# A change to a kernel

A Trainium2 kernel in raw Bass. Each change is traced through the code before it is run; then its result is given, and at the end why.

## The inputs

From the reference program:

~~~python
D_MODEL = 2048
BATCH = 1
SEQ = 512
DEPTH = 1
NORM_EPS = 1e-6
SSD_D_INNER = D_MODEL
SSD_HEAD_DIM = 64
SSD_N_HEADS = SSD_D_INNER // SSD_HEAD_DIM
SSD_D_STATE = 128
SSD_N_GROUPS = 8
SSD_CONV_WIDTH = 4
SSD_CONV_DIM = SSD_D_INNER + 2 * SSD_N_GROUPS * SSD_D_STATE
SSD_CHUNK = 128
HG_D = D_MODEL
HG_N_HEADS = 16
HG_K_DIM = HG_D // HG_N_HEADS
HG_V_DIM = HG_D // HG_N_HEADS
HG_KEY_TOTAL = HG_N_HEADS * HG_K_DIM
HG_VAL_TOTAL = HG_N_HEADS * HG_V_DIM
HG_CHUNK = 64
PEER_HEADS = 8
PEER_N_KEYS = 128
PEER_N_EXPERTS = PEER_N_KEYS * PEER_N_KEYS
PEER_TOPK = 16
PEER_D_QUERY = 256
PEER_D_HALF = PEER_D_QUERY // 2
PEER_TOKEN_BLOCK = 128
IN_SIZES = (SSD_D_INNER, SSD_CONV_DIM, SSD_N_HEADS, HG_KEY_TOTAL, HG_KEY_TOTAL, HG_VAL_TOTAL, HG_D, D_MODEL, D_MODEL)
IN_DIM = SSD_D_INNER + SSD_CONV_DIM + SSD_N_HEADS + 2 * HG_KEY_TOTAL + HG_VAL_TOTAL + HG_D + 2 * D_MODEL
kernel_name = 'hybrid_ssd_hgrn2_peer_block'
_drawn_inputs = setup_inputs
def setup_inputs(seed: int = 0) -> dict:
    key = jax.random.key(seed)
    ks = jax.random.split(key, 24)
    f32 = jnp.float32
    nrm = lambda k, shp, sc: jax.random.normal(k, shp, f32) * sc
    dt0 = jnp.exp(jax.random.uniform(ks[5], (DEPTH, SSD_N_HEADS), f32, np.log(1e-3), np.log(1e-1)))
    return {
        'x': jax.random.normal(ks[0], (BATCH, SEQ, D_MODEL), f32),
        'norm_mix_w': 1.0 + nrm(ks[1], (DEPTH, D_MODEL), 0.02),
        'w_in': nrm(ks[2], (DEPTH, D_MODEL, IN_DIM), D_MODEL ** -0.5),
        'ssd_conv_w': nrm(ks[3], (DEPTH, SSD_CONV_WIDTH, SSD_CONV_DIM), SSD_CONV_WIDTH ** -0.5),
        'ssd_conv_b': nrm(ks[4], (DEPTH, SSD_CONV_DIM), 0.02),
        'ssd_dt_bias': dt0 + jnp.log(-jnp.expm1(-dt0)),
        'ssd_a_log': jnp.log(jax.random.uniform(ks[6], (DEPTH, SSD_N_HEADS), f32, 1.0, 16.0)),
        'ssd_d': 1.0 + nrm(ks[7], (DEPTH, SSD_N_HEADS), 0.1),
        'ssd_norm_w': 1.0 + nrm(ks[8], (DEPTH, SSD_D_INNER), 0.02),
        'hg_lb': nrm(ks[9], (DEPTH + 1, HG_KEY_TOTAL), 0.1),
        'hg_norm_w': 1.0 + nrm(ks[10], (DEPTH, HG_V_DIM), 0.02),
        'w_ssd_br': nrm(ks[11], (DEPTH, SSD_D_INNER, D_MODEL), SSD_D_INNER ** -0.5),
        'w_hg_br': nrm(ks[12], (DEPTH, HG_D, D_MODEL), HG_D ** -0.5),
        'w_out': nrm(ks[13], (DEPTH, D_MODEL, D_MODEL), D_MODEL ** -0.5),
        'norm_ffn_w': 1.0 + nrm(ks[14], (DEPTH, D_MODEL), 0.02),
        'peer_w_q': nrm(ks[15], (DEPTH, D_MODEL, PEER_HEADS * PEER_D_QUERY), D_MODEL ** -0.5),
        'peer_sub_keys': nrm(ks[16], (DEPTH, PEER_HEADS, 2, PEER_N_KEYS, PEER_D_HALF), PEER_D_HALF ** -0.5),
        'peer_u': nrm(ks[17], (DEPTH, PEER_N_EXPERTS, D_MODEL), D_MODEL ** -0.5),
        'peer_v': nrm(ks[18], (DEPTH, PEER_N_EXPERTS, D_MODEL), PEER_HEADS ** -0.5),
        'final_norm_w': 1.0 + nrm(ks[19], (D_MODEL,), 0.02),
    }
def setup_inputs(seed=0):
    import zlib
    import numpy as np
    out = dict(_drawn_inputs(seed))
    spreads = {}
    factors = {'ssd_norm_w': 31.002,
     'hg_lb': 5.271,
     'hg_norm_w': 44.831,
     'final_norm_w': 24.684,
     'norm_ffn_w': 16.513}
    for name, (base, spread) in spreads.items():
        noise = np.random.default_rng([zlib.crc32(name.encode()), seed]).standard_normal(out[name].shape)
        drawn = base * np.exp(spread * noise) if base else spread * noise
        out[name] = __import__('jax').numpy.asarray(drawn.astype(out[name].dtype))
    for name, factor in factors.items():
        out[name] = (out[name] * factor).astype(out[name].dtype)
    return out
~~~

## The kernel

This version passes the check below. Parts that the changes do not touch are left out, as marked.

~~~python
from contextlib import ExitStack, contextmanager
import numpy as np
import concourse.bass as bass
from concourse import mybir
F32 = mybir.dt.float32
F32R = mybir.dt.float32r
U32 = mybir.dt.uint32
ALU = mybir.AluOpType
ACT = mybir.ActivationFunctionType
AX_X = mybir.AxisListType.X
EXP_LN_SET = "natural_log_exp_and_others"
EXP_TANH_SET = "exp_and_others"
P = 128
T = 512
D = 2048
KT = D // P
CH = 128
NC = T // CH
# ... lines 19 to 26 left out
HG_TILES = 4
LEVELS = 7
HALVES = [CH >> (l + 1) for l in range(LEVELS)]
PEER_HEADS = 8
KEYS = 128
TOPK = 16
GT = 32
HK = PEER_HEADS * TOPK
# ... lines 35 to 40 stand in the diff
LATE = KT - EARLY
LAG = 2
DT_FROM = 4
ts = bass.ts
ds = bass.ds
def one(ap):
    return ap.rearrange("a p n -> (a p) n")
def one_of(ap, k):
    return ap[:, ds(k, 1)].rearrange("p a n -> p (a n)")
class Chain:
    def __init__(self, engine, done):
        self.engine, self.done = engine, done
        self.start, self.at, self.per, self.turn = 0, 0, 0, 0
    def after(self, ins):
        self.at += 1
        ins.then_inc(self.done, 1)
        self.engine.wait_ge(self.done, self.turn * self.per + (self.start + self.at))
# ... lines 58 to 66 left out
        def sem(name):
            made.append(ctx.enter_context(nc.semaphore(f"{stage}_{name}")))
            return made[-1]
# ... lines 70 to 75 left out
class Weights:
    def __init__(self, nc, ctx):
        with nc.sbuf_tensor("gate_table", [P, 2 * KEYS * GT], F32, side="right") as table:
# ... lines 79 to 95 stand in the diff
        sem = lambda n: ctx.enter_context(nc.semaphore(f"ring_{n}"))
        self.raw, self.high, self.low = sb("raw", F32), sb("high", F32R), sb("low", F32R)
        self.landed = [sem("landed0"), sem("landed1")]
        self.high_ready, self.low_ready, self.used = sem("high_ready"), sem("low_ready"), sem("used")
        self.base = 0
def load_tile(sp, ring, slot, tile, n):
# ... lines 102 to 105 left out
    sp.dma_start(into, tile).then_inc(ring.landed[slot], 16)
def half_pair(tiles, first, half):
    return tiles[first, :, half * (D // 2):(half + 1) * (D // 2)].rearrange("a p d -> p a d")
def load_ahead(sp, ring, tiles, following):
    if following is not None:
        for s in range(2):
            load_tile(sp, ring, s, following[s], tiles + s)
def split_high(nc, act, ring, slot, n, pair):
    act.wait_ge(ring.landed[slot], 16 * pair + (8 * ring.base + 16))
# ... lines 115 to 143 left out
def start_stage(nc, dram, ring, x, shared, eps, rstd):
    with ExitStack() as ctx:
        sem = ctx.enter_context(semaphores(nc, "start"))
        squares = ctx.enter_context(nc.sbuf_tensor("start_squares", [P, KT, T], F32))
        mean = ctx.enter_context(nc.psum_tensor("start_mean", [P, T], F32))
        landed = [sem(f"landed{q}") for q in range(4)]
# ... lines 150 to 154 left out
        def _(sp):
            for q in range(4):
                sl = slice(q * QUARTER, (q + 1) * QUARTER)
                sp.dma_start(x[:, sl], dram["x_t"][:, sl]).then_inc(landed[q], 16)
                if q == 0:
                    sp.dma_start(shared["ones"][:], dram["ones"]).then_inc(ones_landed, 16)
            for s in range(2):
                sp.dma_start(ring.raw[:, s], dram["w_ssd"][s]).then_inc(ring.landed[s], 16)
# ... lines 163 to 167 left out
        def _(act):
            nc.scalar.preload_act_table_set(EXP_LN_SET)
            for q in range(4):
                act.wait_ge(landed[q], 16)
# ... lines 172 to 175 left out
            nc.scalar.activation(rstd, mean[:], ACT.Ln, bias=eps[:], scale=1.0 / D).then_inc(logged, 1)
# ... lines 177 to 189 left out
        def _(dve):
            nc.vector.memset(eps[:], EPS).then_inc(eps_ready, 1)
            for q in range(4):
# ... lines 193 to 195 left out
                nc.vector.tensor_tensor(squares[:, first], squares[:, first], squares[:, second],
                                        ALU.add).then_inc(paired, 1)
            dve.wait_ge(ring.landed[0], 16)
# ... lines 199 to 202 left out
def ssd_stage(nc, dram, ring, h, const, streams, norm_mix_w, in_rstd, y_out, gates_out, following):
    G = SSD_GROUPS
    with ExitStack() as ctx:
        sb = lambda n, s, dt=F32: ctx.enter_context(nc.sbuf_tensor(f"sb_ssd_{n}", s, dt))
        ps = lambda n, s: ctx.enter_context(nc.psum_tensor(f"ssd_{n}", s, F32))
        sem = ctx.enter_context(semaphores(nc, "ssd"))
# ... lines 209 to 282 left out
        def _(sp):
# ... lines 284 to 288 left out
            def store(f):
                sp.wait_ge(y_ready, f + 1)
                for t in range(2):
                    sp.dma_start(one(y_out[ds(2 * f + t, 1)]), y_norm[:, t]).then_inc(y_stored, 16)
# ... lines 293 to 302 left out
                load_tile(sp, ring, i % 2, dram["w_mix_s"][2 * (LATE + i)], G * SSD_TILES + i)
# ... lines 304 to 396 left out
        def _(pe):
# ... lines 398 to 423 left out
            def turn(dst, src, done):
# ... lines 425 to 427 left out
                last.then_inc(done, 1)
# ... lines 429 to 516 left out
        def _(dve):
# ... lines 518 to 534 left out
            def time_steps():
# ... lines 536 to 542 left out
                v.tensor_scalar(dtw[:], dte[:], 1.0, None, ALU.add).then_inc(dt_ln, 1)
# ... lines 544 to 568 left out
            def sigmoid(u, s):
                dve.wait_ge(tanh_done, SSD_TILES * u + s + 1)
                v.tensor_scalar(sig[:, s], half_tanh[:, s % 2], 1.0, 0.5, ALU.add, ALU.mult).then_inc(sig_done, 1)
# ... lines 572 to 586 left out
            def next_state(p, c):
# ... lines 588 to 591 left out
                else:
                    chain.after(v.tensor_tensor(state[:], state[:],
                                                chunk_dec[:].unsqueeze(2).to_broadcast([P, HPG, HD]), ALU.mult))
                    v.tensor_tensor(state[:], state[:], new, ALU.add).then_inc(state_ready, 1)
# ... lines 596 to 675 left out
                body(u, True, True, True)
            chain.leave(G - 2)
# ... lines 678 to 684 stand in the diff
        sb = lambda n, s, dt=F32: ctx.enter_context(nc.sbuf_tensor(f"sb_hg_{n}", s, dt))
        ps = lambda n, s: ctx.enter_context(nc.psum_tensor(f"hg_{n}", s, F32))
        sem = ctx.enter_context(semaphores(nc, "hg"))
        mask = sb("mask", [P, LEVELS + 1, CH])
# ... lines 689 to 705 left out
        masked = sb("masked", [P, LEVELS + 1, CH])
        probs = sb("probs", [P, 2, CH])
# ... lines 708 to 712 left out
        ps_lev = ps("ps_lev", [P, LEVELS + 1, CH])
        ps_o = ps("ps_o", [P, T])
# ... lines 715 to 720 stand in the diff
        f_exp, q_tanh, g_tanh, f_ready, f_log, b_ready = (
            sem(n) for n in ("f_exp", "q_tanh", "g_tanh", "f_ready", "f_log", "b_ready"))
# ... lines 723 to 741 left out
        def _(sp):
            sp.dma_start(mask[:], dram["level_mask"]).then_inc(consts, 16)
            sp.dma_start(lb_in[:], dram["hg_lb"]).then_inc(consts, 16)
# ... lines 745 to 765 stand in the diff
            nc.scalar.preload_act_table_set(EXP_LN_SET)
            act.wait_ge(lb_step, 1)
            nc.scalar.activation(lb_in[:], lb_in[:], ACT.Exp).then_inc(lb_step, 1)
            def body(u, proj, comp, fin):
                p, e = u - 1, u - 2
                def next_high(s):
                    n = HG_TILES * u + s
# ... lines 773 to 780 left out
                if proj:
                    act.wait_ge(ring.used, ring.base + HG_TILES * u + 3)
# ... lines 783 to 788 left out
                    act.wait_ge(ring.used, ring.base + HG_TILES * u + 4)
# ... lines 790 to 803 left out
                if proj:
                    next_high(3)
                    act.wait_ge(ring.used, ring.base + HG_TILES * u + 6)
                    act.wait_ge(acc_read, HG_TILES * u + 4)
# ... lines 808 to 817 left out
        def _(pe):
# ... lines 819 to 843 left out
            def body(u, proj, comp, fin):
# ... lines 845 to 857 left out
                if fin:
                    pe.wait_ge(squared, e + 1)
                    nc.tensor.matmul(ps_k[:], const["ones"], o_sq[:], start=True, stop=True).then_inc(summed, 1)
                if comp:
                    pe.wait_ge(lev_ready, p + 2)
                    pe.wait_ge(acc_read, HG_TILES * p + 5)
# ... lines 864 to 888 left out
            with pe.Fori(2, H) as u:
                body(u, True, True, True)
            body(H, False, True, True)
            body(H + 1, False, False, True)
        @block.vector
        def _(dve):
# ... lines 895 to 897 left out
            vec.nop().then_inc(a_read, 1)
            vec.nop().then_inc(o_weighed, 1)
# ... lines 900 to 905 stand in the diff
            chain.after(vec.tensor_tensor(lb_max[:], lb_in[:, 0], lb_in[:, 1], ALU.max))
            vec.tensor_tensor(lb_in[:], lb_in[:], lb_max[:].unsqueeze(1).to_broadcast([P, 2, KT]),
                              ALU.subtract).then_inc(lb_step, 1)
            dve.wait_ge(lb_step, 2)
            chain.after(vec.tensor_tensor(lb_max[:], lb_in[:, 0], lb_in[:, 1], ALU.add))
            chain.after(vec.reciprocal(lb_max[:], lb_max[:]))
            chain.after(vec.tensor_tensor(lb[:, 0], lb_in[:, 0], lb_max[:], ALU.mult))
            chain.after(vec.tensor_scalar(lb[:, 1], lb[:, 0], -1.0, 1.0, ALU.mult, ALU.add))
            def low(u, s):
                slot, n = s % 2, HG_TILES * u + s
# ... lines 916 to 918 left out
            def take_f(u):
                dve.wait_ge(f_exp, u + 1)
                vec.tensor_scalar(sg[:], f[:], 1.0, None, ALU.add).then_inc(acc_read, 1)
                dve.wait_ge(acc_read, HG_TILES * u + 3)
                chain.after(vec.reciprocal(sg[:], sg[:]))
                vec.tensor_scalar(f[:], sg[:], lb[:, 1, ds(u, 1)], lb[:, 0, ds(u, 1)],
                                  ALU.mult, ALU.add).then_inc(f_ready, 1)
# ... lines 926 to 934 left out
            def twice_swish(dst, src, tanh_done, value, taken):
                dve.wait_ge(tanh_done, value)
                vec.scalar_tensor_tensor(dst[:], sg[:], 1.0, src[:], ALU.add, ALU.mult).then_inc(acc_read, 1)
                dve.wait_ge(acc_read, taken)
            def take_probs(p, c):
# ... lines 940 to 944 left out
                vec.tensor_reduce(probs[:, c % 2], masked[:].rearrange("p l t -> p t l"), AX_X,
                                  ALU.add).then_inc(probs_ready, 1)
            def next_state(p, c):
# ... lines 948 to 950 left out
                else:
                    vec.scalar_tensor_tensor(state[:], state[:], k_end[:, c:c + 1], ps_state[:],
                                             ALU.mult, ALU.add).then_inc(state_ready, 1)
# ... lines 954 to 1045 left out
def mix_stage(nc, name, w, ring, h, y_src, prior, dst, following, gates=None, split=None):
    with ExitStack() as ctx:
        sb = lambda n, s, dt=F32: ctx.enter_context(nc.sbuf_tensor(f"sb_{name}_{n}", s, dt))
        ps = lambda n, s: ctx.enter_context(nc.psum_tensor(f"{name}_{n}", s, F32))
        sem = ctx.enter_context(semaphores(nc, name))
# ... lines 1051 to 1056 left out
        gate = sb("gate", [P, T])
        mixed = sb("mixed", [P, T])
        before = sb("before", [P, T])
# ... lines 1060 to 1071 left out
        def _(sp):
# ... lines 1073 to 1077 left out
            def load_prior(n):
                if prior is not None:
                    sp.dma_start(before[:], one(prior[ds(n, 1)])).then_inc(before_landed, 16)
            def store(n):
                sp.wait_ge(mixed_ready, n + 1)
                sp.dma_start(one(dst[ds(n, 1)]), mixed[:]).then_inc(stored, 16)
            def load_late(sp):
                for n in range(late, KT):
                    load_tile(sp, ring, n % 2, w[2 * n + 1], n + late)
                    sp.wait_ge(gate_ready, n + 1)
                    sp.dma_start(before[:], gates[n - late]).then_inc(before_landed, 16)
# ... lines 1089 to 1120 left out
        def _(act):
# ... lines 1122 to 1130 left out
            def mixed_high(i):
                count = min(2, KT - 1 - 2 * i)
# ... lines 1133 to 1177 left out
        def _(dve):
# ... lines 1179 to 1185 left out
            def mixed_low(i):
                count = min(2, KT - 1 - 2 * i)
# ... lines 1188 to 1191 left out
            def late_body(n):
                dve.wait_ge(before_landed, 16 * (n - late) + 16)
                dve.wait_ge(mixed_ready, n)
                nc.vector.tensor_scalar(gate[:], before[:], 1.0, 0.5, ALU.add, ALU.mult).then_inc(gate_ready, 1)
# ... lines 1196 to 1198 left out
                nc.vector.tensor_tensor(mixed[:], acc[n % 2][:], gate[:], ALU.mult).then_inc(mixed_ready, 1)
            def body(n, first, last=False):
# ... lines 1201 to 1203 left out
                nc.vector.tensor_scalar(gate[:], half_tanh[:], 1.0, 0.5, ALU.add, ALU.mult).then_inc(gate_ready, 1)
# ... lines 1205 to 1214 left out
                else:
                    chain.after(product_done)
                    dve.wait_ge(before_landed, 16 * n + 16)
                    nc.vector.tensor_tensor(mixed[:], mixed[:], before[:], ALU.add).then_inc(mixed_ready, 1)
# ... lines 1219 to 1232 left out
def out_stage(nc, dram, ring, m, x_mid, x_tok, rstd, const, following):
    with ExitStack() as ctx:
        sb = lambda n, s, dt=F32: ctx.enter_context(nc.sbuf_tensor(f"sb_out_{n}", s, dt))
        sem = ctx.enter_context(semaphores(nc, "out"))
        m_high, m_low = m
        acc = [ctx.enter_context(nc.psum_tensor(f"out_acc{i}", [P, T], F32)) for i in range(2)]
        x_landed, added = sem("x_landed"), sem("added")
# ... lines 1240 to 1249 left out
        def _(sp):
            sp.dma_start(x_mid[:], dram["x_t"]).then_inc(x_landed, 16)
            def store(n, slot):
                sp.wait_ge(turn_read, n + 3)
                sp.dma_start(x_tok[:, :, ds(P * n, P)], tok[:, slot]).then_inc(tok_stored[slot], 16)
# ... lines 1255 to 1269 left out
        def _(act):
# ... lines 1271 to 1273 left out
            def square_of(n, slot):
                act.wait_ge(added, n + 3)
# ... lines 1276 to 1298 left out
            nc.scalar.activation(rstd, mean[:], ACT.Ln, bias=const["eps"], scale=1.0 / D).then_inc(logged, 1)
# ... lines 1300 to 1303 left out
        def _(pe):
            nc.tensor.nop().then_inc(summed, 2)
            def turn(n, slot):
                pe.wait_ge(added, n + 3)
# ... lines 1308 to 1311 left out
            def project(n, slot):
                pe.wait_ge(ring.low_ready, ring.base + n + 1)
                pe.wait_ge(added, n + 1)
# ... lines 1315 to 1331 left out
        def _(dve):
            nc.vector.nop().then_inc(added, 2)
            dve.wait_ge(x_landed, 16)
            with dve.Fori(0, KT // 2) as i:
                for s in range(2):
                    dve.wait_ge(ring.used, ring.base + 2 * i + (s + 3))
                    x = x_mid[:, ds(2 * i + s, 1)].rearrange("p a t -> p (a t)")
                    nc.vector.tensor_tensor(x, x, acc[s][:], ALU.add).then_inc(added, 1)
    ring.base += KT
def gather(pool, rows, table, row_of, k, slot):
    return pool.indirect_dma_start(rows[0:OWN, slot], None, table,
                                   bass.IndirectOffsetOnAxis(ap=row_of[0:OWN, k:k + 1], axis=0))
def route_stage(nc, dram, ring, h, x, norm_w, rstd, const, scratch, row_of, weight, weights, following):
    with ExitStack() as ctx:
        sb = lambda n, s, dt=F32: ctx.enter_context(nc.sbuf_tensor(f"sb_rt_{n}", s, dt))
        ps = lambda n, s: ctx.enter_context(nc.psum_tensor(f"rt_{n}", s, F32))
        sem = ctx.enter_context(semaphores(nc, "rt"))
        HEADS = PEER_HEADS
        FIRST = 4 * HEADS
        BEFORE = 2 * HEADS
        PAIRS = (KEYS - BEFORE) // 2
# ... lines 1353 to 1360 stand in the diff
        table = weights.table[:].rearrange("p (b j t) -> p b j t", b=2, j=KEYS)
        hot1 = sb("hot1", [P, 2, GROUP, KEYS])
        hot2 = sb("hot2", [P, 2, GROUP, KEYS])
        far = sb("far", [P, GROUP, KEYS])
# ... lines 1365 to 1370 stand in the diff
        rows = x.rearrange("p (s a) t -> p s (a t)", s=SLOTS)
        dot = sb("dot", [P, SLOTS])
        dots = sb("dots", [P, HK])
        spare = weights.table[:]
        at = [0]
        def carve(*shape):
            n = int(np.prod(shape))
            at[0] += n
            assert at[0] <= 2 * KEYS * GT
            names = "abcde"[:len(shape)]
            return spare[:, at[0] - n:at[0]].rearrange(
                f"p ({' '.join(names)}) -> p {' '.join(names)}", **dict(zip(names, shape)))
        keys = carve(KT, KEYS)
        query = carve(2, T)
        score = carve(2, NC, KEYS)
        top = carve(2, NC, TOPK)
        top_at = carve(2, NC, TOPK).bitcast(U32)
        top_key = carve(2, NC, TOPK)
        pair = carve(NC, TOPK, TOPK)
        best_at = carve(NC, TOPK).bitcast(U32)
        half_at = carve(NC, TOPK).bitcast(U32)
        half_pos = carve(NC, TOPK)
        hit = pair
        best = carve(NC, PEER_HEADS, TOPK)
        total = carve(NC, PEER_HEADS)
        chosen = carve(2, NC, PEER_HEADS, TOPK)
        acc = [ps(f"acc{i}", [P, T]) for i in range(2)]
        ps_score = [ps(f"score{i}", [P, NC, KEYS]) for i in range(2)]
        ps_gate = [ps(f"gate{i}", [P, T]) for i in range(BANKS)]
        acc_read = sem("acc_read")
        score_done = sem("score_done")
# ... lines 1402 to 1407 left out
        placed = sem("placed")
        made = sem("made")
        taken = sem("taken")
# ... lines 1411 to 1416 stand in the diff
        dot_kept = sem("dot_kept")
        own_gelu = sem("own_gelu")
        v_landed, v_weighted, v_split = sem("v_landed"), sem("v_weighted"), sem("v_split")
        block = ctx.enter_context(nc.Block())
        @block.sync
        def _(sp):
            for half in range(2):
# ... lines 1424 to 1429 stand in the diff
                load_tile(sp, ring, slot, one(dram["u_tiles"][ds(key, 1)]), n)
            def store(n, key, s):
                sp.wait_ge(acc_read, n + 3)
                sp.dma_start(one(scratch["gelu"][ds(key, 1)]), gelu[:, s]).then_inc(gelu_stored[s], 16)
# ... lines 1434 to 1460 left out
            def gate_block(blk, buf):
                with sp.Fori(0, BLOCK_TURNS) as j:
                    turn(blk * BLOCK_TURNS + j + FREE_PAIRS)
                sp.wait_ge(taken, blk * (GT // GROUP) + (GT // GROUP + BANKS))
                sp.dma_start(scratch["gates"][ds(blk, 1)].rearrange("b i j t -> (b i) j t"),
                             table[:, buf]).then_inc(table_stored, 16)
            with sp.Fori(0, BLOCKS // 2) as b2:
                for buf in range(2):
                    gate_block(2 * b2 + buf, buf)
# ... lines 1470 to 1475 stand in the diff
            turn(PAIRS - 2, 1)
            load_ahead(sp, ring, FIRST + 2 * PAIRS, following)
            turn(PAIRS - 1, 0)
            for s in range(2):
                sp.wait_ge(gelu_stored[s], 16 * (KEYS // 2 + 1))
        @block.gpsimd
        def _(pool):
# ... lines 1483 to 1492 stand in the diff
            for k in range(KT):
                act.wait_ge(x_scaled, k + 1)
# ... lines 1495 to 1497 left out
            def activate(n, s, turns):
                act.wait_ge(ring.used, ring.base + n + 3)
                act.wait_ge(gelu_stored[s], 16 * turns + 16)
                nc.scalar.activation(gelu[:, s], acc[s][:, 0:REST], ACT.Gelu).then_inc(acc_read, 1)
# ... lines 1502 to 1514 left out
            for i in range(FREE_PAIRS):
                if i == EXP_AFTER:
                    act.wait_ge(exp_in, 1)
                    nc.scalar.activation(best, best, ACT.Exp).then_inc(exp_done, 1)
                pair(i)
            def ones_of(i, b):
                if b == 0:
                    act.wait_ge(placed, 1)
                act.wait_ge(ones_at, BANKS * i + b)
# ... lines 1524 to 1527 left out
                act.wait_ge(distanced, BANKS * i + (b + 1))
                act.wait_ge(made, BANKS * i + (b + 3))
                nc.scalar.activation(hot2[:, b % 2], far[:], ACT.Relu, bias=const["ones"][:, 0:1],
                                     scale=-1.0).then_inc(ones_at, 1)
            def gate_block(blk, buf):
                act.wait_ge(table_stored, 16 * blk + 16)
                with act.Fori(0, BLOCK_TURNS) as j:
                    i = blk * BLOCK_TURNS + j
                    for s in range(2):
# ... lines 1537 to 1540 left out
                        for b in range(s * BANKS // 2, (s + 1) * BANKS // 2):
                            act.wait_ge(made, BANKS * i + (b + 1 + BANKS))
                            nc.scalar.activation(
                                table[:, buf, :, ds((j * BANKS + b) * GROUP, GROUP)].rearrange("p j t -> p t j"),
                                ps_gate[b][:].rearrange("p (t j) -> p t j", t=GROUP), ACT.Copy).then_inc(taken, 1)
# ... lines 1546 to 1553 left out
            act.wait_ge(dot_kept, HK + SLOTS)
            nc.scalar.activation(dots[0:OWN], dots[0:OWN], ACT.Gelu).then_inc(own_gelu, 1)
        @block.tensor
        def _(pe):
# ... lines 1558 to 1609 left out
            with pe.Fori(0, GATE_PAIRS) as i:
                for s in range(2):
                    project(2 * i + (FIRST + 2 * FREE_PAIRS + s), s)
                    for b in range(s * BANKS // 2, (s + 1) * BANKS // 2):
                        pe.wait_ge(hot_ready, BANKS * i + (b + 1))
                        pe.wait_ge(ones_at, BANKS * i + (b + 1))
                        pe.wait_ge(taken, BANKS * i + (b + 1))
# ... lines 1617 to 1624 left out
        def _(dve):
# ... lines 1626 to 1629 left out
            vec.nop().then_inc(made, BANKS)
            vec.nop().then_inc(taken, BANKS)
# ... lines 1632 to 1652 left out
            for head in range(PEER_HEADS):
                for s in range(2):
                    dve.wait_ge(score_done, 2 * head + s + 3)
                    vec.tensor_copy(score[:, s], ps_score[s][:]).then_inc(score_read, 1)
                    dve.wait_ge(score_read, 2 * head + s + 3)
# ... lines 1658 to 1664 left out
                for half, (op, by) in enumerate(((ALU.logical_shift_right, 4), (ALU.bitwise_and, TOPK - 1))):
                    chain.after(vec.tensor_scalar(half_at, best_at, by, None, op))
                    chain.after(vec.tensor_copy(half_pos, half_at))
                    chain.after(vec.tensor_tensor(
                        hit, half_pos.unsqueeze(3).to_broadcast(full),
                        count[:, 0:TOPK].unsqueeze(1).unsqueeze(1).to_broadcast(full), ALU.is_equal))
                    chain.after(vec.tensor_tensor(hit, hit, top_key[:, half].unsqueeze(2).to_broadcast(full),
                                                  ALU.mult))
                    chain.after(vec.tensor_reduce(chosen[:, half, :, head], hit, AX_X, ALU.add))
            flat = best.rearrange("p c h k -> p (c h) k")
            of_rows = total.rearrange("p c h -> p (c h)").unsqueeze(2).to_broadcast([P, NC * PEER_HEADS, TOPK])
            chain.after(vec.tensor_copy(total, best[:, :, :, 0]))
            vec.tensor_tensor(flat, flat, of_rows, ALU.subtract).then_inc(exp_in, 1)
            dve.wait_ge(exp_done, 1)
            chain.after(vec.tensor_reduce(total, best, AX_X, ALU.add))
            chain.after(vec.reciprocal(total, total))
            vec.tensor_tensor(flat, flat, of_rows, ALU.mult).then_inc(gates_ready, 1)
            first_at = [chosen[0:OWN, half, 0].rearrange("p h k -> p (h k)") for half in range(2)]
            chain.after(vec.scalar_tensor_tensor(dots[0:OWN], first_at[1], float(KEYS), first_at[0],
                                                 ALU.mult, ALU.add))
            vec.tensor_copy(row_of[0:OWN], dots[0:OWN]).then_inc(own_ready, 1)
            dve.wait_ge(gates_ready, 1)
            chain.after(vec.tensor_copy(weight[0:OWN], best[0:OWN, 0].rearrange("p h k -> p (h k)")))
            dve.wait_ge(turned, 1)
# ... lines 1689 to 1694 stand in the diff
                vec.tensor_tensor_reduce(rows[0:OWN, slot], rows[0:OWN, slot], h_tok[0:OWN], 1.0, 0.0,
                                         ALU.mult, ALU.add, dot[0:OWN, slot:slot + 1]).then_inc(dotted, 1)
                dve.wait_ge(dotted, k + (1 + SLOTS))
                vec.tensor_copy(dots[0:OWN, ds(k, 1)], dot[0:OWN, slot:slot + 1]).then_inc(dot_kept, 1)
            def hot_rows(i, b):
                dve.wait_ge(made, BANKS * i + (b + 3))
                for g in range(GROUP):
                    t = (i * BANKS + b) * GROUP + (OWN + g)
                    ins = vec.tensor_scalar(hot1[:, b % 2, g], count[:], place[:, 0, ds(t, 1)], gate[:, ds(t, 1)],
# ... lines 1704 to 1710 left out
            with dve.Fori(0, GATE_PAIRS // 2) as i:
# ... lines 1712 to 1720 left out
                    take_dot(4 * i + (2 * q + 1), 2 * q + 1, i)
            late = FIRST + 2 * FREE_PAIRS + 2 * GATE_PAIRS + 1
# ... lines 1723 to 1729 stand in the diff
                    dve.wait_ge(v_split, 1)
                    vec.tensor_tensor(weights.low0, weights.w, weights.high0.bitcast(F32), ALU.subtract)
                done, following_dots = (min(HK, dots_from + j + j // 2), min(HK, dots_from + j + 1 + (j + 1) // 2))
                for k in range(done, following_dots):
                    take_dot(k, k % SLOTS, k // SLOTS)
            dve.wait_ge(own_gelu, 1)
            vec.tensor_tensor(weight[0:OWN], weight[0:OWN], dots[0:OWN], ALU.mult)
    ring.base += KT + KEYS
def output_stage(nc, dram, ring, x_tok, const, scratch, row_of, weight, weights, out):
    with ExitStack() as ctx:
        sb = lambda n, s, dt=F32: ctx.enter_context(nc.sbuf_tensor(f"sb_op_{n}", s, dt))
        sem = ctx.enter_context(semaphores(nc, "op"))
        GROUP = VGROUP
        N = KEYS // GROUP
        BANKS = 8
        BLOCKS = REST // CH
# ... lines 1746 to 1761 left out
        norm_landed, in_landed = sem("norm_landed"), sem("in_landed")
# ... lines 1763 to 1779 left out
        def _(sp):
# ... lines 1781 to 1786 left out
            for i in range(2):
                sl = slice(i * HALF, (i + 1) * HALF)
                sp.dma_start(x_tok[:, :, sl], scratch["x_tok"][:, :, sl]).then_inc(x_landed[i], 16)
# ... lines 1790 to 1799 left out
            for i, c in enumerate(FINISH):
                for half in range(2):
                    sp.wait_ge(out_ready, 2 * i + half + 1)
                    sl = slice(half * HALF, (half + 1) * HALF)
                    sp.dma_start(out[:, c, sl], x_tok[:, c, sl]).then_inc(out_stored, 16)
# ... lines 1805 to 1812 left out
        def _(act):
            def high(g, s):
                act.wait_ge(ring.landed[s % 2], 32 * g + (8 * ring.base + 16 * (s // 2) + 16))
# ... lines 1816 to 1835 left out
            for i, c in enumerate(FINISH):
                act.wait_ge(sums_ready, i + 1)
                nc.scalar.activation(rstd[:, c:c + 1], sums[:, c, 0:1], ACT.Ln, bias=const["eps"],
                                     scale=1.0 / D).then_inc(logged, 1)
# ... lines 1840 to 1865 left out
        def _(dve):
            vec = nc.vector
            chain = Chain(dve, vec_done)
            vec.nop().then_inc(out_added, BANKS)
            vec.nop().then_inc(summed, 4)
            def add_rows(k, slot, turn):
                dve.wait_ge(gathered[slot], 16 * turn + 16)
                dve.wait_ge(summed, k + 4)
                vec.scalar_tensor_tensor(x_tok[0:OWN, 0], rows[0:OWN, slot], weight[0:OWN, ds(k, 1)],
                                         x_tok[0:OWN, 0], ALU.mult, ALU.add).then_inc(summed, 1)
            def low(n, slot):
                dve.wait_ge(ring.high_ready, ring.base + n + 1)
# ... lines 1878 to 1884 stand in the diff
                vec.tensor_tensor(w_low[buf], w, w_high[buf].bitcast(F32), ALU.subtract).then_inc(w_ready, 1)
            def add_output(g, half, i, buf):
# ... lines 1887 to 1891 left out
                x = x_tok[:, 1 + i // 2, at:at + T]
                vec.tensor_tensor(x, x, ps_out[(2 * OUTS * buf + OUTS * half + i) % BANKS][:],
                                  ALU.add).then_inc(out_added, 1)
# ... lines 1895 to 1928 left out
            def sum_of(c):
                vec.tensor_tensor(sums[:, c, 0:1], sums[:, c, 0:1], sums[:, c, 1:2], ALU.add).then_inc(sums_ready, 1)
# ... lines 1931 to 1951 left out
            dve.wait_ge(summed, HK + 4)
            dve.wait_ge(out_added, 2 * OUTS * last + (OUTS + BANKS))
# ... lines 1954 to 1958 left out
            dve.wait_ge(out_added, 2 * OUTS * last + (OUTS + BANKS + 2))
# ... lines 1960 to 1963 left out
            dve.wait_ge(out_added, 2 * OUTS * last + (OUTS + BANKS + 4))
# ... lines 1965 to 1971 left out
            dve.wait_ge(out_added, 2 * OUTS * last + (2 * OUTS + BANKS))
# ... lines 1973 to 1976 left out
def peer_front(nc, dram, ring, h, const, vecs, scratch, row_of, weight, later):
    following = [half_pair(dram["v_tiles"], slice(2 * s, 2 * s + 2), 0) for s in range(2)]
    with ExitStack() as tmp:
# ... lines 1980 to 1983 left out
        route_stage(nc, dram, ring, h, x_mid[:], vecs["norm_ffn_w"], rstd[:], const, scratch, row_of, weight, weights,
                    following)
    return weights
def peer_back(nc, dram, ring, const, scratch, row_of, weight, weights, out):
    with ExitStack() as ctx:
        x_tok = ctx.enter_context(nc.sbuf_tensor("x_tok_back", [P, NC, D], F32))
        output_stage(nc, dram, ring, x_tok, const, scratch, row_of, weight, weights, out)
SHAPES = {
    "x_t": [P, KT, T], "norm_mix_w": [P, KT], "norm_ffn_w": [P, KT], "final_norm_w": [P, D],
    "w_ssd": [SSD_GROUPS * SSD_TILES, P, D], "w_dt": [P, KT, SSD_HEADS],
    "w_hg": [HG_HEADS * HG_TILES, P, D],
    "w_mix_s": [2 * KT, P, D], "w_mix_h": [2 * KT, P, D], "w_out": [KT, P, D], "w_query": [KT, P, D],
    "u_tiles": [KEYS, P, D], "v_tiles": [KEYS, P, D],
    "u_rows": [KEYS * KEYS, D],
    "conv_w": [P, SSD_GROUPS * 4 * (CONV + 1)], "dt_bias": [P, SSD_HEADS], "a_log": [P, SSD_HEADS],
# ... lines 1999 to 2005 stand in the diff
    out = nc.dram_tensor("out_tok", [NC, P, D], F32, kind="ExternalOutput").ap().rearrange("c p d -> p c d")
    y_ssd = nc.dram_tensor("y_ssd", [KT, P, T], F32).ap()
    gates_s = nc.dram_tensor("gates_s", [EARLY, P, T], F32).ap()
    y_hg = nc.dram_tensor("y_hg", [KT, P, T], F32).ap()
# ... lines 2010 to 2016 stand in the diff
        row_of, weight = sb("row_of", [P, HK], U32), sb("own_weight", [P, HK])
        dram["v_rows"] = dram["v_tiles"].rearrange("a p n -> (a p) n")
        with ExitStack() as rings:
            ring = Ring(nc, rings)
            later = ctx.enter_context(ExitStack())
            with ExitStack() as products:
                h = [products.enter_context(nc.sbuf_tensor(f"h_{n}", [P, KT, T], F32R)) for n in ("high", "low")]
                with ExitStack() as tmp:
                    streams = tmp.enter_context(nc.sbuf_tensor("streams", [P, 3 * SSD_TILES, T], F32))
# ... lines 2026 to 2032 stand in the diff
            peer_back(nc, dram, ring, const, scratch, row_of[:], weight[:], weights, out)
def constants(nc, ctx):
    sb = lambda n, s: ctx.enter_context(nc.sbuf_tensor(n, s, F32))
# ... lines 2036 to 2038 left out
    const = {n: shared[n][:] for n in ("ident", "ones", "later", "upto")}
    const["eps"] = eps[:]
    return const, eps, {n: shared[n] for n in ("norm_mix_w", "norm_ffn_w")}, shared
def tiles_of(w):
    n = w.shape[1] // P
    return w.reshape(KT, P, n, P).transpose(2, 1, 0, 3).reshape(n, P, D)
def columns(v):
    return v.reshape(KT, P).T
def laid_out(inp):
    a = {k: np.asarray(v) for k, v in inp.items()}
# ... lines 2049 to 2062 left out
    r["w_mix_s"] = np.stack([gs, tiles_of(a["w_ssd_br"][0])], 1).reshape(-1, P, D)
# ... lines 2064 to 2068 left out
    r["v_tiles"] = a["peer_v"][0].reshape(KEYS, KEYS, D).transpose(1, 0, 2)
    cw = np.concatenate([a["ssd_conv_w"][0], a["ssd_conv_b"][0][None]], 0)
    r["conv_w"] = cw.reshape(CONV + 1, -1, P)[:, order].transpose(2, 1, 0).reshape(P, -1)
    r["dt_bias"] = np.broadcast_to(a["ssd_dt_bias"][0], (P, SSD_HEADS))
    r["a_log"] = np.broadcast_to(a["ssd_a_log"][0], (P, SSD_HEADS))
    r["ssd_d"] = columns(np.repeat(a["ssd_d"][0], HD))
    r["hg_lb"] = a["hg_lb"].reshape(2, KT, P).transpose(2, 0, 1)
    r["hg_norm_w"] = a["hg_norm_w"][0][:, None]
    r["sub_keys"] = a["peer_sub_keys"][0].reshape(KT, KEYS, P).transpose(2, 0, 1)
    i = np.arange(P)
    r["ident"] = np.eye(P, dtype=np.float32)
    r["ones"] = np.ones((P, P), np.float32)
    r["later"] = (i[:, None] > i[None]).astype(np.float32)
    r["upto"] = (i[:, None] <= i[None]).astype(np.float32)
    s, t = i[:, None], i[None]
# ... lines 2084 to 2089 stand in the diff
    from concourse.bass_utils import run_bass_kernel_spmd
    nc = bacc.Bacc("TRN2", target_bir_lowering=False, num_devices=1)
    program(nc)
    got = run_bass_kernel_spmd(nc, [laid_out(inputs)], core_ids=[0]).results[0]["out_tok"]
    return np.ascontiguousarray(got.reshape(T, D))[None]
~~~

## The check

Each version is built for the chip and then run in the instruction-level simulator with its race detector on. The run must end, and the outputs must be finite and agree with the reference within bounds. A version can fail by a data race, a semaphore race, a deadlock, NaN or inf, wrong values, a read of memory that it has not written, or a refusal by the build. The simulator fills memory that was never written with NaN and refuses most reads of bytes that still belong to an earlier tile.

## Change 1, to the kernel above

~~~diff
--- before.py
+++ after.py
@@ -35,6 +35,7 @@
 PIECE = 4
 OWN = CH
 REST = T - OWN
+MADE = REST - CH
 VGROUP = 4
 NEG = -3.0e38
 EARLY = 8
@@ -79,17 +80,19 @@
             self.table = table
         sb = lambda n, s, dt=F32: ctx.enter_context(nc.sbuf_tensor(f"weights_{n}", s, dt, side="right"))[:]
         self.gelu, self.w = sb("gelu", [P, VGROUP, REST]), sb("w", [P, VGROUP, REST])
-        self.gate = sb("gate", [P, REST // GT, VGROUP, GT])
+        self.gate = sb("gate", [P, MADE // GT, VGROUP, GT])
+        self.gate_added = sb("gate_added", [P, VGROUP, CH])
         self.high0, self.low0 = sb("high0", [P, VGROUP, REST], F32R), sb("low0", [P, VGROUP, REST], F32R)
     def load(self, sp, scratch, g, landed):
         sp.dma_start(self.gelu, scratch["gelu"][ds(VGROUP * g, VGROUP)].rearrange("a p t -> p a t")
                      ).then_inc(landed, 16)
         sp.dma_start(self.gate, scratch["gates"][:, :, ds(VGROUP * g, VGROUP)].rearrange("b i j t -> i b j t")
                      ).then_inc(landed, 16)
+        sp.dma_start(self.gate_added, scratch["gates_added"][:, ds(VGROUP * g, VGROUP)]).then_inc(landed, 16)
     def weigh(self, vec):
-        by_block = lambda x: x.rearrange("p j (b t) -> p j b t", t=GT)
-        return vec.tensor_tensor(by_block(self.w), by_block(self.gelu), self.gate.rearrange("p b j t -> p j b t"),
-                                 ALU.mult)
+        by_block = lambda x: x[:, :, 0:MADE].rearrange("p j (b t) -> p j b t", t=GT)
+        vec.tensor_tensor(by_block(self.w), by_block(self.gelu), self.gate.rearrange("p b j t -> p j b t"), ALU.mult)
+        return vec.tensor_tensor(self.w[:, :, MADE:REST], self.gelu[:, :, MADE:REST], self.gate_added, ALU.mult)
 class Ring:
     def __init__(self, nc, ctx):
         sb = lambda n, dt: ctx.enter_context(nc.sbuf_tensor(f"ring_{n}", [P, 2, D], dt))
@@ -678,7 +681,7 @@
             body(G, False, True, True)
             body(G + 1, False, False, True)
     ring.base += G * SSD_TILES + EARLY
-def hg_stage(nc, dram, ring, h, const, y_out, following):
+def hg_stage(nc, dram, ring, h, const, y_out, added, following):
     H = HG_HEADS
     L7, L8, LK, LQ = LEVELS, LEVELS + 1, LEVELS + 2, LEVELS + 3
     with ExitStack() as ctx:
@@ -715,6 +718,8 @@
         ps_state = ps("ps_state", [P, P])
         ps_v = ps("ps_v", [P, T])
         ps_k = ps("ps_k", [P, T])
+        zeros = sb("zeros", [P, T])
+        zeros_made, zeroed = sem("zeros_made"), sem("zeroed")
         consts = sem("consts")
         lb_step = sem("lb_step")
         acc_read = sem("acc_read")
@@ -745,21 +750,33 @@
             sp.dma_start(norm_w[:], dram["hg_norm_w"]).then_inc(o_stored, 16)
             for s in range(2, HG_TILES):
                 load_tile(sp, ring, s % 2, dram["w_hg"][s], s)
+            runs = added.rearrange("i j t -> i (j t)").rearrange("i (n w) -> i n w", w=T)
+            RUNS = KEYS * CH // T // H
+            def zero(u):
+                sp.dma_start(runs[:, ds(RUNS * u, RUNS)], zeros[:].unsqueeze(1).to_broadcast([P, RUNS, T])
+                             ).then_inc(zeroed, 16)
             def store(p):
                 sp.wait_ge(o_ready, p + 2)
                 sp.dma_start(one(y_out[ds(p, 1)]), o_norm[:]).then_inc(o_stored, 16)
+            sp.wait_ge(zeros_made, 1)
             for n in range(HG_TILES, 3 * HG_TILES):
                 load_tile(sp, ring, n % 2, dram["w_hg"][n], n)
+                if n % HG_TILES == 1:
+                    zero(n // HG_TILES - 1)
             with sp.Fori(3, H) as u:
                 for s in range(HG_TILES):
                     n = HG_TILES * u + s
                     load_tile(sp, ring, s % 2, one(dram["w_hg"][ds(n, 1)]), n)
                     if s == 1:
                         store(u - 3)
+                    if s == 2:
+                        zero(u - 1)
+            zero(H - 1)
             load_ahead(sp, ring, H * HG_TILES, following)
             for p in range(H - 3, H):
                 store(p)
             sp.wait_ge(o_stored, 16 + 16 * H)
+            sp.wait_ge(zeroed, 16 * H)
         @block.scalar
         def _(act):
             chain = Chain(act, act_done)
@@ -900,6 +917,7 @@
             vec.nop().then_inc(o_ready, 1)
             vec.nop().then_inc(lev_ready, 1)
             vec.memset(eps4[:], 4.0 * EPS)
+            vec.memset(zeros[:], 0.0).then_inc(zeros_made, 1)
             dve.wait_ge(consts, 32)
             dve.wait_ge(o_stored, 16)
             chain.after(vec.tensor_scalar(norm_w[:], norm_w[:], 0.5, None, ALU.mult))
@@ -1353,8 +1371,8 @@
         GROUP = 4
         BANKS = 4
         BLOCK_TURNS = GT // GROUP // BANKS
-        GATE_PAIRS = REST // GROUP // BANKS
-        BLOCKS = REST // GT
+        GATE_PAIRS = MADE // GROUP // BANKS
+        BLOCKS = MADE // GT
         FREE_PAIRS, EXP_AFTER = 3, 2
         SLOTS = 4
         LATE_PAIRS = PAIRS - FREE_PAIRS - GATE_PAIRS
@@ -1365,6 +1383,10 @@
         place = sb("place", [P, 2, T])
         gate = rstd
         gelu = sb("gelu", [P, 2, REST])
+        added_gate = sb("added_gate", [P, HK])
+        added_place = sb("added_place", [P, HK])
+        added_at = sb("added_at", [P, HK], U32)
+        token = sb("token", [P, 1])
         count = sb("count", [P, P])
         ident = sb("ident", [P, P], F32R)
         h_tok = sb("h_tok", [P, D])
@@ -1411,6 +1433,8 @@
         table_stored = sem("table_stored")
         ident_ready, h_turned, h_taken = sem("ident_ready"), sem("h_turned"), sem("h_taken")
         own_ready = sem("own_ready")
+        token_landed, added_ready = sem("token_landed"), sem("added_ready")
+        added = [sem(f"added{i}") for i in range(PEER_HEADS)]
         x_scaled, x_high, x_low = sem("x_scaled"), sem("x_high"), sem("x_low")
         gathered = [sem(f"gathered{i}") for i in range(SLOTS)]
         dotted = sem("dotted")
@@ -1424,6 +1448,7 @@
                 a, b = slice(half * KT // 2, (half + 1) * KT // 2), slice(half * P // 2, (half + 1) * P // 2)
                 sp.dma_start(keys[:, a], dram["sub_keys"][:, a]).then_inc(table_stored, 16)
                 sp.dma_start(count[:, b], dram["count"][:, b]).then_inc(gelu_stored[half], 16)
+            sp.dma_start(token[:], dram["token"]).then_inc(token_landed, 16)
             def load_query(n, head, s):
                 load_tile(sp, ring, s, one(dram["w_query"][ds(2 * head + s, 1)]), n)
             def load_keys(n, key, slot):
@@ -1470,6 +1495,8 @@
             with sp.Fori(FREE_PAIRS + GATE_PAIRS, PAIRS - 2) as i:
                 turn(i)
             sp.wait_ge(table_stored, 16 * (BLOCKS + 2))
+            for done in added:
+                sp.wait_ge(done, 16 * TOPK)
             for s in range(2):
                 sp.wait_ge(gelu_stored[s], 16 * (VGROUP // 2 + 1))
             weights.load(sp, scratch, 0, v_landed)
@@ -1483,10 +1510,20 @@
             def fetch(k):
                 pool.wait_ge(dotted, k + 1)
                 gather(pool, rows, dram["u_rows"], row_of, k, k % SLOTS).then_inc(gathered[k % SLOTS], 16)
+            def add_gates(e):
+                head = e // TOPK
+                if e % TOPK == 0 and head > 0:
+                    pool.wait_ge(added[head - 1], 16 * TOPK)
+                pool.indirect_dma_start(scratch["gates_added"].rearrange("i j (t a) -> (i j t) a", a=1),
+                                        bass.IndirectOffsetOnAxis(ap=added_at[:, e:e + 1], axis=0),
+                                        added_gate[:, e:e + 1], None, compute_op=ALU.add).then_inc(added[head], 16)
             split_low_all(nc, pool, ring, FIRST + 2 * FREE_PAIRS)
             pool.wait_ge(own_ready, 1)
             for k in range(HK):
                 fetch(k)
+                if k == 0:
+                    pool.wait_ge(added_ready, 1)
+                add_gates(k)
         @block.scalar
         def _(act):
             nc.scalar.activation(ident[:], const["ident"], ACT.Copy).then_inc(ident_ready, 1)
@@ -1689,6 +1726,13 @@
             vec.tensor_copy(place[:, 0], ps_gate[0][:])
             vec.tensor_scalar(place[:, 1], ps_gate[1][:], -1.0, None, ALU.mult).then_inc(placed, 1)
             chain.after(vec.tensor_copy(gate[:], ps_gate[2][:]))
+            last_chunk = lambda x: x[:, NC - 1].rearrange("p h k -> p (h k)")
+            vec.tensor_copy(added_gate[:], last_chunk(best))
+            chain.after(vec.scalar_tensor_tensor(added_place[:], last_chunk(chosen[:, 0]), float(KEYS),
+                                                 last_chunk(chosen[:, 1]), ALU.mult, ALU.add))
+            dve.wait_ge(token_landed, 16)
+            chain.after(vec.tensor_scalar(added_place[:], added_place[:], float(CH), token[:, 0:1], ALU.mult, ALU.add))
+            vec.tensor_copy(added_at[:], added_place[:]).then_inc(added_ready, 1)
             def take_dot(k, slot, turn):
                 dve.wait_ge(gathered[slot], 16 * turn + 16)
                 dve.wait_ge(dot_kept, k + 1)
@@ -1723,7 +1767,7 @@
             dots_from = 2 * GATE_PAIRS
             for j in range(2 * LATE_PAIRS):
                 if j == 2 * LATE_PAIRS - 2:
-                    dve.wait_ge(v_landed, 32)
+                    dve.wait_ge(v_landed, 48)
                     weights.weigh(vec).then_inc(v_weighted, 1)
                 low(late + j, (j + 1) % 2)
                 if j == 2 * LATE_PAIRS - 2:
@@ -1878,7 +1922,7 @@
                 vec.tensor_tensor(v_low[slot], ring.raw[:, slot % 2], v_high[slot].bitcast(F32),
                                   ALU.subtract).then_inc(ring.low_ready, 1)
             def weigh(g):
-                dve.wait_ge(in_landed, 32 * g)
+                dve.wait_ge(in_landed, 48 * g)
                 weights.weigh(vec).then_inc(weighted, 1)
             def weights_low(g, buf):
                 dve.wait_ge(w_split, g)
@@ -1999,7 +2043,7 @@
     "ssd_d": [P, KT], "ssd_norm_w": [P, KT], "hg_lb": [P, 2, KT], "hg_norm_w": [P, 1],
     "sub_keys": [P, KT, KEYS],
     "ident": [P, P], "ones": [P, P], "later": [P, P], "upto": [P, P], "level_mask": [P, LEVELS + 1, P],
-    "count": [P, P],
+    "count": [P, P], "token": [P, 1],
 }
 def program(nc):
     dram = {n: nc.dram_tensor(n, s, F32, kind="ExternalInput").ap() for n, s in SHAPES.items()}
@@ -2010,7 +2054,7 @@
     mix_s = nc.dram_tensor("mix_s", [KT, P, T], F32).ap()
     mix = nc.dram_tensor("mix", [KT, P, T], F32).ap()
     scratch = {n: nc.dram_tensor(n, s, F32).ap() for n, s in (
-        ("gates", [REST // GT, P, KEYS, GT]), ("gelu", [KEYS, P, REST]), ("x_tok", [P, NC, D]))}
+        ("gates", [MADE // GT, P, KEYS, GT]), ("gates_added", [KEYS, KEYS, CH]), ("gelu", [KEYS, P, REST]), ("x_tok", [P, NC, D]))}
     with ExitStack() as ctx:
         sb = lambda n, s, dt=F32: ctx.enter_context(nc.sbuf_tensor(n, s, dt))
         const, eps, vecs, shared = constants(nc, ctx)
@@ -2026,7 +2070,7 @@
                     rstd = tmp.enter_context(nc.sbuf_tensor("in_rstd", [P, T], F32))
                     start_stage(nc, dram, ring, streams[:, 0:KT], shared, eps, rstd[:])
                     ssd_stage(nc, dram, ring, h, const, streams, vecs["norm_mix_w"], rstd, y_ssd, gates_s, dram["w_hg"])
-                hg_stage(nc, dram, ring, h, const, y_hg, dram["w_mix_s"])
+                hg_stage(nc, dram, ring, h, const, y_hg, scratch["gates_added"], dram["w_mix_s"])
                 mix_stage(nc, "mix_s", dram["w_mix_s"], ring, h, y_ssd, None, mix_s, dram["w_mix_h"], gates=gates_s)
                 mix_stage(nc, "mix_h", dram["w_mix_h"], ring, h, y_hg, mix_s, mix, dram["w_out"], split=h)
                 weights = peer_front(nc, dram, ring, h, const, vecs, scratch, row_of[:], weight[:], later)
@@ -2084,6 +2128,7 @@
     levels = [(s // (2 * w) == t // (2 * w)) & (s // w % 2 == 0) & (t // w % 2 == 1) for w in HALVES]
     r["level_mask"] = np.stack(levels + [s == t], 1).astype(np.float32)
     r["count"] = np.broadcast_to(i.astype(np.float32), (P, P))
+    r["token"] = i[:, None].astype(np.float32)
     return {n: np.ascontiguousarray(r[n]) for n in SHAPES}
 def kernel(**inputs):
     import concourse.bacc as bacc
~~~

### Trace

1. Hunks in order.
- `MADE = REST - CH` = 256.
- `Weights`: `gate` goes from 12 to 8 blocks. `gate_added` [P,4,128] is new, `load` gets a third DMA, and `weigh` becomes two instructions.
- `hg_stage`: new argument `added`, SBUF `zeros` (2048 B), semaphores `zeros_made` and `zeroed`, and SP zero-fill DMAs.
- DVE memset of `zeros`.
- `route_stage`: `GATE_PAIRS` and `BLOCKS` come from `MADE`. New SBUF `added_gate`, `added_place`, `added_at` and `token`. New semaphores `token_landed`, `added_ready`, `added[0..7]`.
- SP loads `token` and waits for `added`. Pool issues accumulating scatters. DVE computes their indices.
- `v_landed` 32 to 48, and `in_landed` 32g to 48g.
- DRAM `gates_added` [128,128,128], shrunken `gates`, input `token`.

2. Zero fill. `RUNS = 128*128/512/16` = 2, so `runs` is [128,32,512]. For n = 4..11, n%4==1 gives n=5 (zero 0) and n=9 (zero 1). The loop u=3..15 gives zero 2..14, and the tail gives zero 15. That is 16 DMAs covering runs 0..31. `sp.wait_ge(zeroed, 16 * H)` asks for 256 = 16*16. The source is covered by `zeros_made` after the memset. Does the memset wait on anything from SP? It precedes `dve.wait_ge(consts, 32)`, so it does not. This closes before the stage ends.

3. Index formula. The index is (chosen0*128 + chosen1)*128 + token, with maximum 2^21-1. VectorE arithmetic is exact below 2^24. The view is "(i j t)". Is i chosen0? The row index for `v_rows` is chosen1*128 + chosen0, and `v_tiles` is transposed to [j,i,D], so chosen0 is i. `load` takes `[:, ds(VGROUP * g, VGROUP)]`, which has i on partitions. Tokens of chunk 3 are REST columns 256..383, which is `MADE:REST`. Correct.

4. Duplicate indices. Each scatter has one index per partition, and `token` differs on each, so a DMA never repeats a destination. Within one head the 16 experts differ. Two heads may name one expert. The Trainium skill's DMA page says an accumulate beside another access of the same bytes loses data unless the earlier semaphore is awaited. `pool.wait_ge(added[head - 1], 16 * TOPK)` waits for all 256 increments of the previous head, and earlier heads follow by chain. Accumulation is on the Pool queue, as required.

5. Operands of the scatter. `added_gate` is copied before `added_at`, whose copy increments `added_ready`. VectorE is strict FIFO, and the two chain waits after the first copy come in between. `token` is awaited at 16. `best` was normalised under `gates_ready`, awaited earlier. `best` and `chosen` lie in the table. Can ACT overwrite them first? ACT's first table write needs `made` at 5, hence a PE gate product after `hot_ready`, which comes from DVE's later `hot_rows`. Closed.

6. Counts. GATE_PAIRS = 16, BLOCKS = 8, LATE_PAIRS = 56-3-16 = 37. The gate loop has 8 trips of 4 dots, giving 32, and `dots_from` = 32. At j=63 the bound is 32+64+32 = 128, so all dots are taken before j=72. `late` = 71, odd as 87 was. `table_stored` ends at 16*(8+2) = 160. `v_landed` gets three increments of 16 = 48, and `in_landed` 48 per group.

7. Is there a cycle through SP's wait for `added`? Fetch 127 needs `dotted` at 128, so dot 123. That is taken at j=61, tile 132. SP stops only after turn 53, with pairs well past tile 132 loaded. No later tile is needed for the scatters. No cycle shows.

8. Space in route, since the sum is near the limit. `Weights` opens `gate_table` inside a `with` that ends before `gelu`, `w`, `gate`, `high0`, `low0` are allocated, so these reuse its right-hand bytes. Without that overlay the sum would exceed 224 KiB. The table is 2*128*32*4 = 32768 B. The weights are 5*6144 = 30720 B before. After the change `gate` 4096 + `gate_added` 2048 again make 30720. So the lowest 2048 B of the table are not reserved by anything once the `with` has ended.

9. Left side in bytes during route, before the change.
- `h`: 65536. Ring: 49152. `x_mid`: 32768. Running total 147456.
- Four constant squares 2048, `eps` 4, norms 128, `row_of` and `own_weight` 1024, `rstd` 2048: 152708.
- `hot1`, `hot2`, `far`: 10240, giving 162948.
- `place` 4096, `gelu` 3072, `count` and `ident` 1024: 171140.
- `h_tok` 8192, `dot` 16, `dots` 512: 179860.

The Trainium skill's SBUF page gives about 208 KiB usable, 212992 B. The table then starts at about 180,000. Before the change the left stack ends about 200 B below it (less any padding).

10. After the change the left side gains 3*512 + 4 = 1540 B: 181400. The reservation starts at about 182,100, so the allocator sees about 700 B free and need not refuse. Yet the left end is about 1,300 B above the table's start. The last allocations, `dots` (512), `dot` (16) and about 800 B of `h_tok`, now lie on the first bytes of `weights.table`. The allocation lines of `x_mid` and `rstd` are left out; their sizes come from the `x_t` DMA and the 512-column use of `gate`.

11. What uses those bytes together? The first 1,300 B or so of the table are `table[:, 0]`, j = 0..10. ACT writes them by `nc.scalar.activation(table[:, buf, :, ...])` in every even block, and SP stores them. DVE's `take_dot` reads `h_tok[0:OWN]`, writes `dot`, and stores into `dots` through the same gate loop. ACT waits on `made` and `table_stored`; DVE waits on `gathered`, `dotted` and `dot_kept`. Nothing orders an ACT table write with the first `take_dot` call that follows the matching `hot_rows`. This is a data race on SBUF, and it would also spoil `h_tok` and `dots`. Earlier, `keys` sits at the table's start too, but its reads precede the dots.

12. Remaining places. `weigh`'s second instruction carries the increment, and FIFO order covers the first. The growth of 2048 B in the HGRN2 stage cannot be totalled from the printed lines.

13. Weighing. The scatter arithmetic, zeroing and counts all close. The one fault found is the table's unreserved 2048 B, into which 1540 new bytes push `dots`, `dot` and the tail of `h_tok`. It depends on the usable size being near 208 KiB; with the full 224 KiB nothing would overlap. The forecast is a data race between ACT's table writes and DVE's dot work, with wrong values as its consequence.

Verdict before the run: it fails with a data race (chance of passing: 40 in 100).

### Result

The version failed with a data race.

~~~text
RaceCondition: Single-core race (core 0)
READ(gate_table) without proper synchronization with prior op WRITE(sb_rt_h_tok) which is DVE instruction #1757, but this READ is only synchronized with DVE instructions through #1753.
Prior Instruction I-10537 : DVE TensorCopy out=[dt.float32@sb_rt_h_tok_set+1536:[[2048, 128], [1, 512]]] in=[dt.float32@rt_gate3_set:[[512, 128], [1, 512]]]  update:S[rt_h_taken]++1
Current Instruction I-9525 :  PE Matmult wait:S[rt_score_read]>=1 out=[dt.float32@rt_score0_set:[[512, 128], [1, 128]]] in=[dt.float32@gate_table_set:[[8192, 128], [1, 128]], dt.float32@gate_table_set+2048:[[8192, 128], [1, 128]]] start_tensor_calc=True stop_tensor_calc=True tile_size=(128, 128) tile_position=(0, 0) 
~~~

## Trying a fix

Step 10 found it: `h_tok` runs onto `weights.table`. The READ is PE's query product on `keys` in `gate_table`; the WRITE is DVE #1757's last quarter of `sb_rt_h_tok`, ordered only through #1753. The left side must shrink; `gate` has unused columns 0:128 and 384:512.

~~~diff
--- before.py
+++ after.py
@@ -1384,6 +1384,6 @@
         gate = rstd
         gelu = sb("gelu", [P, 2, REST])
-        added_gate = sb("added_gate", [P, HK])
-        added_place = sb("added_place", [P, HK])
+        added_gate = gate[:, 0:HK]
+        added_place = gate[:, REST:T]
         added_at = sb("added_at", [P, HK], U32)
         token = sb("token", [P, 1])
@@ -1393,5 +1393,5 @@
         rows = x.rearrange("p (s a) t -> p s (a t)", s=SLOTS)
         dot = sb("dot", [P, SLOTS])
-        dots = sb("dots", [P, HK])
+        dots = gate[:, REST:T]
         spare = weights.table[:]
         at = [0]
~~~

Three 512-byte tensors go, so the left side ends near 179864, below the table at about 180,000. `hot_rows` reads `gate` only at 128..383. `dots` first serves before `gate` is filled, `added_place` after, and `take_dot` later still. The risks are a left-out late read of `rstd`, alignment padding beyond the about 200 spare bytes, and a scatter or count fault in the new code that the early race hid. Chance of passing: 72 in 100.

The patched version passed the check.

The run confirms that the layout fits and that `dots`, `added_place` and `added_gate` can share `rstd`'s columns; the patched version was not run on a chip. It cures the overlap and gives up no part of the change, adding no order. The 2048 B that `Weights` leaves unreserved remain, with a counted gap of about 200 B before padding. A reservation there would guard against such an overlap, but by the count it would not by itself make the tensors of change 1 fit: the left side would still end about 1,300 B above the table's start. The two hunks were not tested apart.

## Why change 1 failed

The deciding rule comes from the code: once the `with` around `gate_table` has closed, its reservation no longer protects a view still in use. Before change 1 the lowest 2048 B of `weights.table`, and so of its view `spare`, were unreserved too, and only the left side's end, about 200 B below them before padding, counted partly over left-out lines, kept them safe. A chip would be harmed, since two live tensors share bytes; a wait that put the score matmul after the copy into `h_tok` would not save `keys`.

The trace in hindsight. The forecast of a data race was right. Steps 8 to 10 decided it: the unreserved 2048 B and the overlap of about 1,300 B before padding recount correctly, though step 9 rested in part on left-out allocation lines.

Step 11 closed the reported pair wrongly: "Earlier, `keys` sits at the table's start too, but its reads precede the dots". Dots are not the relevant access there; the copy into `h_tok` is. Step 13 therefore names "ACT's table writes and DVE's dot work", where the run reports a DVE write and a PE read. ACT against dots is likely a further effect of the same overlap; no run showed it. The patched version leaves room for both.

The doubt in step 13 about 208 or 224 KiB is settled in that the tensors do overlap.

To carry over. When a change adds SBUF tensors to a stage that still uses a view whose reservation has been closed, add up the opposite stack against that view's full extent, then check every early user of the shared bytes as well as the late ones.
